# Order of piece loading and gate-projection matmuls in the first column-projection pass of the fused GLA block

A Trainium2 kernel in Tile, reviewed for correctness before it was run.

## The reference

~~~python
import jax, jax.numpy as jnp
from jax import lax
import numpy as np
D_MODEL = 2048
BATCH = 1
SEQ = 256
DEPTH = 1
GLA_HEADS = 4
GLA_KEY_DIM = D_MODEL // 2
GLA_VALUE_DIM = D_MODEL
GLA_HEAD_K = GLA_KEY_DIM // GLA_HEADS
GLA_HEAD_V = GLA_VALUE_DIM // GLA_HEADS
GK_RANK = 16
GATE_LOGIT_NORMALIZER = 16.0
CHUNK = 64
CONV_WIDTH = D_MODEL
CONV_K = 3
FFN_HIDDEN = ((8 * D_MODEL + 3 * 256 - 1) // (3 * 256)) * 256
EPS = 1e-6
IN_SPLITS = [
    GLA_KEY_DIM,
    GLA_KEY_DIM,
    GLA_VALUE_DIM,
    GLA_VALUE_DIM,
    GK_RANK,
    CONV_WIDTH,
    CONV_WIDTH,
    CONV_WIDTH,
    D_MODEL,
    D_MODEL,
]
IN_COLS = int(sum(IN_SPLITS))
SPLIT_IDX = [int(i) for i in np.cumsum(IN_SPLITS)[:-1]]
kernel_name = "hybrid_gla_shortconv_gated_merge"
def rmsnorm(x, w):
    xf = x.astype(jnp.float32)
    y = xf * lax.rsqrt(jnp.mean(xf * xf, axis=-1, keepdims=True) + EPS)
    return (y * w.astype(jnp.float32)).astype(x.dtype)
def gla_chunked(q, k, v, log_g):
    b_, s, h, dk = q.shape
    dv = v.shape[-1]
    n = s // CHUNK
    f32 = jnp.float32
    def chunks(t):
        return t.astype(f32).reshape(b_, n, CHUNK, h, t.shape[-1]).transpose(1, 0, 3, 2, 4)
    qc = chunks(q) * (dk ** -0.5)
    kc = chunks(k)
    vc = chunks(v)
    gc = chunks(log_g)
    bcum = jnp.cumsum(gc, axis=3)
    b_last = bcum[..., -1:, :]
    q_dec = qc * jnp.exp(bcum)
    k_dec = kc * jnp.exp(-bcum)
    k_to_end = kc * jnp.exp(b_last - bcum)
    causal = jnp.tril(jnp.ones((CHUNK, CHUNK), dtype=bool))
    scores = jnp.einsum('nbhik,nbhjk->nbhij', q_dec, k_dec)
    scores = jnp.where(causal, scores, 0.0)
    o_intra = jnp.einsum('nbhij,nbhjv->nbhiv', scores, vc)
    def step(state, inp):
        q_d, k_e, v_n, decay = inp
        o_inter = jnp.einsum('bhik,bhkv->bhiv', q_d, state)
        state = state * decay[:, :, 0, :, None] + jnp.einsum('bhjk,bhjv->bhkv', k_e, v_n)
        return state, o_inter
    state0 = jnp.zeros((b_, h, dk, dv), f32)
    _, o_inter = lax.scan(step, state0, (q_dec, k_to_end, vc, jnp.exp(b_last)))
    o = o_intra + o_inter
    return o.transpose(1, 0, 3, 2, 4).reshape(b_, s, h, dv)
def causal_depthwise_conv(u, w):
    s = u.shape[1]
    up = jnp.pad(u, ((0, 0), (CONV_K - 1, 0), (0, 0)))
    return sum(up[:, j:j + s, :] * w[j] for j in range(CONV_K))
def hybrid_mixer(h, w_in, w_gk_up, b_gk_up, gla_norm_w, conv_w, w_out):
    b_, s, _ = h.shape
    proj = jnp.einsum('bsd,de->bse', h, w_in)
    (q, k, v, g_out, gk_low, gate_b, gate_c, xc, merge_a, merge_b) = jnp.split(proj, SPLIT_IDX, axis=-1)
    gk = jnp.einsum('bsr,rk->bsk', gk_low, w_gk_up) + b_gk_up
    log_g = jax.nn.log_sigmoid(gk.astype(jnp.float32)) / GATE_LOGIT_NORMALIZER
    o = gla_chunked(q.reshape(b_, s, GLA_HEADS, GLA_HEAD_K),
                    k.reshape(b_, s, GLA_HEADS, GLA_HEAD_K),
                    v.reshape(b_, s, GLA_HEADS, GLA_HEAD_V),
                    log_g.reshape(b_, s, GLA_HEADS, GLA_HEAD_K))
    o = rmsnorm(o, gla_norm_w).astype(h.dtype)
    y_a = (o * jax.nn.silu(g_out.reshape(b_, s, GLA_HEADS, GLA_HEAD_V))).reshape(b_, s, GLA_VALUE_DIM)
    y_b = gate_b * causal_depthwise_conv(gate_c * xc, conv_w)
    merged = jax.nn.sigmoid(merge_a) * y_a + jax.nn.sigmoid(merge_b) * y_b
    return jnp.einsum('bse,ed->bsd', merged, w_out)
def swiglu(h, w_gate_up, w_down):
    gu = jnp.einsum('bsd,df->bsf', h, w_gate_up)
    gate, up = jnp.split(gu, [FFN_HIDDEN], axis=-1)
    return jnp.einsum('bsf,fd->bsd', jax.nn.silu(gate) * up, w_down)
def setup_inputs(seed: int = 0) -> dict:
    key = jax.random.key(seed)
    ks = jax.random.split(key, 12)
    f32 = jnp.float32
    nrm = lambda k, shape, scale: jax.random.normal(k, shape, f32) * scale
    return {
        "x": nrm(ks[0], (BATCH, SEQ, D_MODEL), 1.0),
        "mix_norm_w": 1.0 + nrm(ks[1], (DEPTH, D_MODEL), 0.02),
        "w_in": nrm(ks[2], (DEPTH, D_MODEL, IN_COLS), D_MODEL ** -0.5),
        "w_gk_up": nrm(ks[3], (DEPTH, GK_RANK, GLA_KEY_DIM), GK_RANK ** -0.5),
        "b_gk_up": nrm(ks[4], (DEPTH, GLA_KEY_DIM), 0.1),
        "gla_norm_w": 1.0 + nrm(ks[5], (DEPTH, GLA_HEAD_V), 0.02),
        "conv_w": nrm(ks[6], (DEPTH, CONV_K, CONV_WIDTH), CONV_K ** -0.5),
        "w_out": nrm(ks[7], (DEPTH, D_MODEL, D_MODEL), D_MODEL ** -0.5),
        "ffn_norm_w": 1.0 + nrm(ks[8], (DEPTH, D_MODEL), 0.02),
        "w_gate_up": nrm(ks[9], (DEPTH, D_MODEL, 2 * FFN_HIDDEN), D_MODEL ** -0.5),
        "w_down": nrm(ks[10], (DEPTH, FFN_HIDDEN, D_MODEL), FFN_HIDDEN ** -0.5),
        "final_norm_w": 1.0 + nrm(ks[11], (D_MODEL,), 0.02),
    }
def reference(x, mix_norm_w, w_in, w_gk_up, b_gk_up, gla_norm_w, conv_w, w_out,
              ffn_norm_w, w_gate_up, w_down, final_norm_w):
    h = x
    for l in range(DEPTH):
        h = h + hybrid_mixer(rmsnorm(h, mix_norm_w[l]), w_in[l], w_gk_up[l], b_gk_up[l],
                             gla_norm_w[l], conv_w[l], w_out[l])
        h = h + swiglu(rmsnorm(h, ffn_norm_w[l]), w_gate_up[l], w_down[l])
    return rmsnorm(h, final_norm_w)
_drawn_inputs = setup_inputs
def setup_inputs(seed=0):
    import zlib
    import numpy as np
    out = dict(_drawn_inputs(seed))
    spreads = {}
    factors = {'b_gk_up': 4.433, 'gla_norm_w': 8.0, 'ffn_norm_w': 4.424, 'final_norm_w': 2.909}
    for name, (base, spread) in spreads.items():
        noise = np.random.default_rng([zlib.crc32(name.encode()), seed]).standard_normal(out[name].shape)
        drawn = base * np.exp(spread * noise) if base else spread * noise
        out[name] = __import__('jax').numpy.asarray(drawn.astype(out[name].dtype))
    for name, factor in factors.items():
        out[name] = (out[name] * factor).astype(out[name].dtype)
    return out
~~~

## The kernel before

This version read memory that it had not written, or went out of bounds:

~~~text
RuntimeError: Attempt to read data for sbuf tensor gw_108 (id: 8) accessed memory that's partially uninitialized
~~~

~~~python
from contextlib import ExitStack
import concourse.bass as bass
import concourse.tile as tile
from concourse import mybir
from concourse._compat import with_exitstack
from concourse.masks import make_identity
F32 = mybir.dt.float32
F32R = mybir.dt.float32r
I8 = mybir.dt.int8
AF = mybir.ActivationFunctionType
ALU = mybir.AluOpType
AX = mybir.AxisListType
P = 128
T = 256
NT = T // P
D = 2048
KC = D // P
H = 4
DK = 256
DV = 512
C = 64
NCH = T // C
NM = 1024 // P
RANK = 16
FF = 5632
EPS = 1e-6
PIECE = 1024
Q0 = 0
K0 = 1024
V0 = 2048
G0 = 4096
GK0 = 6144
GB0 = 6160
GC0 = 8208
XC0 = 10256
MA0 = 12304
MB0 = 14352
def plan():
    groups = []
    def w_in(key, c0, n):
        groups.append((key, "w_in", 0, KC, c0, n))
    for i in range(H):
        w_in(f"k{i}", K0 + i * 256, 256)
        w_in(f"q{i}", Q0 + i * 256, 256)
        w_in(f"v{i}", V0 + i * 512, 512)
    for i in range(4):
        for name, c0 in (("gc", GC0), ("xc", XC0), ("gb", GB0), ("g", G0), ("ma", MA0), ("mb", MB0)):
            w_in(f"{name}{i}", c0 + i * 512, 512)
    for n in range(4):
        groups.append((f"wo{n}", "w_out", 0, KC, n * 512, 512))
    for half, (f0, f1) in enumerate(HALVES):
        for f in range(f0, f1):
            groups.append((f"fg{f}", "w_gu", 0, KC, f * 512, 512))
            groups.append((f"fu{f}", "w_gu", 0, KC, FF + f * 512, 512))
        for n, (c0, w) in enumerate(DOWN[half]):
            groups.append((f"dn{half}_{n}", "w_dn", f0 * 512, (f1 - f0) * 4, c0, w))
    return groups
HALVES = ((0, 6), (6, 11))
DOWN = (
    ((0, 512), (512, 512), (1024, 512), (1536, 512)),
    ((0, 512), (512, 512), (1024, 512), (1536, 256), (1792, 256)),
)
def piece_list():
    out = []
    for key, mat, r0, nk, c0, w in plan():
        n = PIECE // w
        out.append([(key, mat, r0 + k * P, k, min(n, nk - k), c0, w) for k in range(0, nk, n)])
    first = [p for pair in zip(out[0], out[1]) for p in pair]
    return first + [p for g in out[2:] for p in g]
@with_exitstack
def block_kernel(ctx, tc, x, xt, cols_in, gkw_in, gku_in, gnw, conv_w, finw, w_in, w_out, w_gu, w_dn, out):
    nc = tc.nc
    mats = {"w_in": w_in, "w_out": w_out, "w_gu": w_gu, "w_dn": w_dn}
    const = ctx.enter_context(tc.tile_pool(name="const", bufs=1))
    res = ctx.enter_context(tc.tile_pool(name="res", bufs=1))
    wraw = ctx.enter_context(tc.tile_pool(name="wraw", bufs=4))
    whi = ctx.enter_context(tc.tile_pool(name="whi", bufs=7))
    wlo = ctx.enter_context(tc.tile_pool(name="wlo", bufs=7))
    junk_pool = ctx.enter_context(tc.tile_pool(name="junk", bufs=1))
    small = ctx.enter_context(tc.tile_pool(name="small", bufs=2))
    aT = ctx.enter_context(tc.tile_pool(name="aT", bufs=1))
    pmm = ctx.enter_context(tc.tile_pool(name="pmm", bufs=6, space=bass.MemoryType.PSUM))
    pax = ctx.enter_context(tc.tile_pool(name="pax", bufs=2, space=bass.MemoryType.PSUM))
    LOOK = 6
    stream = piece_list()
    at_matrix = {}
    ready = {}
    hooks = {}
    count = {"loaded": 0, "used": 0, "tick": 0}
    pending = []
    def load_piece():
        i = count["loaded"]
        count["loaded"] += 1
        if i in hooks:
            hooks.pop(i)()
        key, mat, _, k0, n, _, w = stream[i]
        j = at_matrix.get(mat, 0)
        at_matrix[mat] = j + 1
        raw = wraw.tile([P, n, w], F32, tag="raw", name="raw")
        nc.sync.dma_start(raw, mats[mat][j, :, :n * w].rearrange("p (k c) -> p k c", c=w))
        hi = whi.tile([P, n, w], F32R, tag="hi", name="hi")
        nc.scalar.copy(hi, raw)
        lo = wlo.tile([P, n, w], F32R, tag="lo", name="lo")
        nc.vector.tensor_tensor(out=lo, in0=raw, in1=hi.bitcast(F32), op=ALU.subtract)
        ready[(key, k0)] = (hi, lo, n)
    def later(delay, fn):
        pending.append((count["tick"] + delay, fn))
    def tick():
        count["tick"] += 1
        due = [p for p in pending if p[0] <= count["tick"]]
        for p in due:
            pending.remove(p)
            p[1]()
    def take(key, k0):
        while count["loaded"] < len(stream) and count["loaded"] <= count["used"] + LOOK:
            load_piece()
        return ready.pop((key, k0))
    def used(n=1):
        count["used"] += n
        for _ in range(n):
            tick()
    def mm3(ps, sh, sl, mh, ml, first, last):
        nc.tensor.matmul(ps, lhsT=sh, rhs=ml, start=first, stop=False)
        nc.tensor.matmul(ps, lhsT=sl, rhs=mh, start=False, stop=False)
        nc.tensor.matmul(ps, lhsT=sh, rhs=mh, start=False, stop=last)
    def tok_piece(ps, t, piece, k0, nk, ah, al):
        hi, lo, n = piece
        ts = slice(t * P, (t + 1) * P)
        for k in range(n):
            kk = k0 + k
            mm3(ps, ah[:, kk, ts], al[:, kk, ts], hi[:, k, :], lo[:, k, :], kk == 0, kk == nk - 1)
    def mm_tok(key, nk, w, ah, al):
        ps = [pmm.tile([P, w], F32, tag="mm", name=f"{key}_{t}") for t in range(NT)]
        for k0 in range(0, nk, PIECE // w):
            piece = take(key, k0)
            for t in range(NT):
                tok_piece(ps[t], t, piece, k0, nk, ah, al)
            used()
        return ps
    def col_piece(ps, piece, k0, ah, al):
        hi, lo, n = piece
        for m in range(2):
            ms = slice(m * P, (m + 1) * P)
            for k in range(n):
                kk = k0 + k
                mm3(ps[m], hi[:, k, ms], lo[:, k, ms], ah[:, kk, :], al[:, kk, :], kk == 0, kk == KC - 1)
    def mm_cols(keys, ah, al, each=None):
        ps = {key: [pmm.tile([P, T], F32, tag="mm", name=f"{key}_{m}") for m in range(2)] for key in keys}
        for k0 in range(0, KC, 4):
            if each:
                each(k0)
            for key in keys:
                col_piece(ps[key], take(key, k0), k0, ah, al)
                used()
        return [ps[key] for key in keys]
    cols = const.tile([P, 40], F32, name="cols")
    nc.scalar.dma_start(cols, cols_in)
    mixc, bgk, ffc = cols[:, 0:16], cols[:, 16:24], cols[:, 24:40]
    warm = const.tile([P, 512], mybir.dt.bfloat16, name="warm")
    nc.vector.memset(warm, 0.0)
    warm_ps = pax.tile([P, 512], F32, tag="ax", name="warm_ps")
    for i in range(WARM):
        nc.tensor.matmul(warm_ps, lhsT=warm[:, :P], rhs=warm, start=True, stop=True)
    mix = ExitStack()
    mpool = mix.enter_context(tc.tile_pool(name="mpool", bufs=1))
    gla = ExitStack()
    gpool = gla.enter_context(tc.tile_pool(name="gpool", bufs=1))
    gw = gpool.tile([P, KC, P], F32R, tag="bc", name="gw")
    nc.gpsimd.memset(gw.bitcast(F32)[:, :, 32:P], 0.0)
    gkr = gpool.tile([P, KC, RANK], F32, tag="gkr", name="gkr")
    xh = aT.tile([P, KC, T], F32R, tag="ah", name="xh")
    xl = aT.tile([P, KC, T], F32R, tag="al", name="xl")
    def load_x(xs, k0, k1):
        q = k0 - k0 % 4
        nc.sync.dma_start(xs[:, k0 - q:k1 - q, :], xt[:, k0 * T:k1 * T].rearrange("p (k t) -> p k t", t=T))
    def split_x(xs, q):
        for j in range(4):
            k = 4 * q + j
            nc.scalar.activation(xh[:, k, :], xs[:, j, :], AF.Copy, scale=mixc[:, k:k + 1])
            nc.vector.scalar_tensor_tensor(out=xl[:, k, :], in0=xs[:, j, :], scalar=mixc[:, k:k + 1],
                                           in1=xh[:, k, :].bitcast(F32), op0=ALU.mult, op1=ALU.subtract)
    h = res.tile([P, NT, D], F32, name="h")
    xv = x.rearrange("(t p) d -> p t d", p=P)
    def start0():
        xs = wraw.tile([P, 4, T], F32, tag="raw", name="xs")
        load_x(xs, 0, 2)
        nc.scalar.dma_start(gkr, gkw_in.rearrange("p (k r) -> p k r", r=RANK))
        load_x(xs, 2, 4)
        split_x(xs, 0)
        nc.scalar.copy(gw[:, :, 0:RANK], gkr)
        nc.vector.tensor_tensor(out=gw[:, :, RANK:2 * RANK], in0=gkr, in1=gw[:, :, 0:RANK].bitcast(F32),
                                op=ALU.subtract)
    def start(q):
        xs = wraw.tile([P, 4, T], F32, tag="raw", name="xs")
        load_x(xs, 4 * q, 4 * q + 4)
        split_x(xs, q)
    hooks[0] = start0
    for q in range(1, 4):
        hooks[2 * q] = lambda q=q: start(q)
    def square_sum(src, acc):
        junk = junk_pool.tile([P, 512], F32, tag="junk", name="junk")
        nc.scalar.activation(junk[:, :src.shape[-1]], src, AF.Square, accum_out=acc)
    def rstd_of(ss, n, name):
        r = const.tile(list(ss.shape), F32, name=name)
        nc.scalar.activation(r, ss, AF.Sqrt, bias=eps, scale=1.0 / n)
        nc.vector.reciprocal(r, r)
        return r
    def transpose_gain(c0, hi, lo):
        ps = pax.tile([P, 2, T], F32, tag="ax", name="tr")
        for j in range(2):
            for t in range(NT):
                nc.tensor.transpose(out=ps[:, j, t * P:(t + 1) * P],
                                    in_=h[:, t, (c0 + j) * P:(c0 + j + 1) * P], identity=ident)
        for j in range(2):
            c = c0 + j
            nc.scalar.activation(hi[:, c, :], ps[:, j, :], AF.Copy, scale=ffc[:, c:c + 1])
            nc.vector.scalar_tensor_tensor(out=lo[:, c, :], in0=ps[:, j, :], scalar=ffc[:, c:c + 1],
                                           in1=hi[:, c, :].bitcast(F32), op0=ALU.mult, op1=ALU.subtract)
    def transpose_block(src, t, hi, lo, c0):
        ps = pax.tile([P, 4, P], F32, tag="ax", name="trb")
        for j in range(4):
            nc.tensor.transpose(out=ps[:, j, :], in_=src[:, j * P:(j + 1) * P], identity=ident)
        ts = slice(t * P, (t + 1) * P)
        nc.scalar.copy(hi[:, c0:c0 + 4, ts], ps)
        nc.vector.tensor_tensor(out=lo[:, c0:c0 + 4, ts], in0=ps,
                                in1=hi[:, c0:c0 + 4, ts].bitcast(F32), op=ALU.subtract)
    gk_ps = pmm.tile([P, T], F32, tag="mm", name="gk_ps")
    def gk_chunks(k0):
        for k in range(k0, k0 + 4):
            nc.tensor.matmul(gk_ps, lhsT=gw[:, k, :], rhs=xl[:, k, :], start=k == 0, stop=False)
            nc.tensor.matmul(gk_ps, lhsT=gw[:, k, :], rhs=xh[:, k, :], start=False, stop=k == KC - 1)
    take_first = mm_cols(["k0", "q0"], xh, xl, gk_chunks)
    for j in range(4):
        nc.sync.dma_start(h[:, :, j * 512:(j + 1) * 512], xv[:, :, j * 512:(j + 1) * 512])
    ident = const.tile([P, P], F32, name="ident")
    make_identity(nc, ident)
    ones = const.tile([P, P], F32, name="ones")
    nc.gpsimd.memset(ones, 1.0)
    eps = const.tile([P, 1], F32, name="eps")
    nc.gpsimd.memset(eps, EPS)
    gnb = const.tile([P, DV], F32, name="gnb")
    nc.scalar.dma_start(gnb, gnw.to_broadcast([P, DV]))
    maskf = const.tile([P, P], F32, name="maskf")
    nc.gpsimd.affine_select(out=maskf, in_=ones, pattern=[[1, P]], compare_op=ALU.is_ge,
                            fill=0.0, base=0, channel_multiplier=-1)
    mask = const.tile([P, NT, P], I8, name="mask")
    for t in range(NT):
        nc.vector.tensor_copy(mask[:, t, :], maskf)
    restart = const.tile([P, T], F32, name="restart")
    nc.gpsimd.memset(restart, 1.0)
    nc.gpsimd.memset(restart.rearrange("p (n c) -> p n c", c=C)[:, :, 0:1], 0.0)
    ssx4 = const.tile([P, NT, 4], F32, name="ssx4")
    for j in range(4):
        for t in range(NT):
            square_sum(h[:, t, j * 512:(j + 1) * 512], ssx4[:, t, j:j + 1])
    ssx = const.tile([P, NT], F32, name="ssx")
    nc.vector.tensor_reduce(out=ssx, in_=ssx4, axis=AX.X, op=ALU.add)
    r1 = rstd_of(ssx, D, "r1")
    rb = const.tile([P, T], F32, name="rb")
    for t in range(NT):
        spread = small.tile([P, P], F32, tag="spread", name="spread")
        nc.vector.tensor_scalar(out=spread, in0=ones, scalar1=r1[:, t:t + 1], scalar2=None, op0=ALU.mult)
        rb_ps = pax.tile([P, P], F32, tag="ax", name="rb_ps")
        nc.tensor.matmul(rb_ps, lhsT=spread, rhs=ident, start=True, stop=True)
        nc.vector.tensor_copy(rb[:, t * P:(t + 1) * P], rb_ps)
    gku = wraw.tile([P, 1024], F32, tag="raw", name="gku")[0:96, :]
    nc.scalar.dma_start(gku, gku_in)
    gus = gpool.tile([P, NT * DV], F32R, tag="vh", name="gus")[0:96, :]
    nc.scalar.copy(gus, gku)
    nc.vector.tensor_tensor(out=gus[64:96, :], in0=gku[64:96, :], in1=gus[64:96, :].bitcast(F32), op=ALU.subtract)
    gkl = gpool.tile([32, T], F32, tag="gkl", name="gkl")
    nc.vector.tensor_tensor(out=gkl, in0=gk_ps[0:32, :], in1=rb[0:32, :], op=ALU.mult)
    gks = gpool.tile([96, T], F32R, tag="gks", name="gks")
    nc.scalar.copy(gks[0:32, :], gkl)
    nc.vector.tensor_tensor(out=gks[32:64, :], in0=gkl, in1=gks[0:32, :].bitcast(F32), op=ALU.subtract)
    nc.scalar.copy(gks[64:96, :], gkl)
    za = gpool.tile([P, NM, T], F32, tag="ek", name="za")
    zm = gpool.tile([P, NM, T], F32, tag="eq", name="zm")
    def decay_logits(m0):
        zp = pax.tile([P, 2, T], F32, tag="ax", name="zp")
        for j in range(2):
            nc.tensor.matmul(zp[:, j, :], lhsT=gus[:, (m0 + j) * P:(m0 + j + 1) * P], rhs=gks, start=True, stop=True)
        for j in range(2):
            m = m0 + j
            nc.scalar.activation(za[:, m, :], zp[:, j, :], AF.Abs, bias=bgk[:, m:m + 1])
            nc.vector.tensor_scalar(out=zm[:, m, :], in0=zp[:, j, :], scalar1=bgk[:, m:m + 1], scalar2=0.0,
                                    op0=ALU.add, op1=ALU.min)
    bc = gpool.tile([P, NM, T], F32, tag="bc", name="bc")
    eq = gpool.tile([P, NM, T], F32, tag="eq", name="eq")
    ek = gpool.tile([P, NM, T], F32, tag="ek", name="ek")
    exk = gpool.tile([P, NM, P], F32, tag="exk", name="exk")
    exq = gpool.tile([P, NM, P], F32, tag="exq", name="exq")
    def decay_tables():
        nc.scalar.activation(za, za, AF.Sigmoid)
        nc.scalar.activation(za, za, AF.Ln)
        nc.vector.tensor_tensor(out=zm, in0=zm, in1=za, op=ALU.add)
        for m in range(NM):
            nc.vector.tensor_tensor_scan(out=bc[:, m, :], data0=restart, data1=zm[:, m, :],
                                         initial=0.0, op0=ALU.mult, op1=ALU.add)
        s = 1.0 / 16.0
        def ch(n):
            return bc[:, :, n * C:(n + 1) * C]
        def last(n):
            return bc[:, :, (n + 1) * C - 1:(n + 1) * C].to_broadcast([P, NM, C])
        nc.vector.tensor_tensor(out=exk[:, :, 0:C], in0=last(0), in1=ch(0), op=ALU.subtract)
        nc.vector.tensor_tensor(out=exk[:, :, 0:C], in0=exk[:, :, 0:C], in1=last(1), op=ALU.add)
        nc.vector.tensor_tensor(out=exk[:, :, C:P], in0=last(1), in1=ch(1), op=ALU.subtract)
        nc.vector.tensor_copy(exq[:, :, 0:C], ch(2))
        nc.vector.tensor_tensor(out=exq[:, :, C:P], in0=ch(3), in1=last(2), op=ALU.add)
        nc.scalar.activation(exk, exk, AF.Exp, scale=s)
        nc.scalar.activation(exq, exq, AF.Exp, scale=s)
        for n in (0, 2):
            nc.vector.tensor_tensor(out=eq[:, :, n * C:(n + 1) * C], in0=ch(n), in1=last(n), op=ALU.subtract)
            nc.vector.tensor_copy(eq[:, :, (n + 1) * C:(n + 2) * C], ch(n + 1))
        nc.scalar.activation(ek, eq, AF.Exp, scale=-s)
        nc.scalar.activation(eq, eq, AF.Exp, scale=s)
    for i in range(4):
        later(1, lambda i=i: decay_logits(2 * i))
    later(2, decay_tables)
    def decayed(i, kr, qr):
        ms = slice(2 * i, 2 * i + 2)
        for e, r in ((eq, qr), (ek, kr), (exq, qr[:, :, P:T]), (exk, kr[:, :, 0:P])):
            nc.vector.tensor_tensor(out=e[:, ms], in0=e[:, ms], in1=r, op=ALU.mult)
    sc = {}
    def scores(i):
        ps = pax.tile([P, 3, P], F32, tag="ax", name="sc_ps")
        ms = (2 * i, 2 * i + 1)
        for t in range(NT):
            ts = slice(t * P, (t + 1) * P)
            for j, m in enumerate(ms):
                nc.tensor.matmul(ps[:, t, :], lhsT=ek[:, m, ts], rhs=eq[:, m, ts], start=j == 0, stop=j == 1)
        for j, m in enumerate(ms):
            nc.tensor.matmul(ps[:, 2, :], lhsT=exk[:, m, :], rhs=exq[:, m, :], start=j == 0, stop=j == 1)
        raw = gpool.tile([P, 3, P], F32, tag="scr", name="scr")
        nc.gpsimd.memset(raw[:, 0:2, :], 0.0)
        nc.vector.copy_predicated(out=raw[:, 0:2, :], mask=mask, data=ps[:, 0:2, :])
        nc.scalar.copy(raw[:, 2, :], ps[:, 2, :])
        sh = gpool.tile([P, 3, P], F32R, tag="sch", name="sch", bufs=2)
        nc.scalar.copy(sh, raw)
        sl = gpool.tile([P, 3, P], F32R, tag="scl", name="scl", bufs=2)
        nc.vector.tensor_tensor(out=sl, in0=raw, in1=sh.bitcast(F32), op=ALU.subtract)
        sc[i] = (sh, sl)
    o = mpool.tile([P, NT, D], F32, name="o")
    sso = const.tile([P, NT, H], F32, name="sso")
    def attend(i, vh, vl):
        hs = slice(i * DV, (i + 1) * DV)
        sh, sl = sc.pop(i)
        ps = [pax.tile([P, DV], F32, tag="ax", name="o_ps") for t in range(NT)]
        mm3(ps[0], sh[:, 0, :], sl[:, 0, :], vh[:, 0, :], vl[:, 0, :], True, True)
        mm3(ps[1], sh[:, 2, :], sl[:, 2, :], vh[:, 0, :], vl[:, 0, :], True, False)
        mm3(ps[1], sh[:, 1, :], sl[:, 1, :], vh[:, 1, :], vl[:, 1, :], False, True)
        for t in range(NT):
            nc.scalar.copy(o[:, t, hs], ps[t])
            square_sum(o[:, t, hs], sso[:, t, i:i + 1])
    for i in range(H):
        kps, qps = take_first if i == 0 else mm_cols([f"k{i}"], xh, xl) + mm_cols([f"q{i}"], xh, xl)
        kr = gpool.tile([P, 2, T], F32, tag="kr", name="kr", bufs=2)
        qr = gpool.tile([P, 2, T], F32, tag="qr", name="qr", bufs=2)
        for j in range(2):
            nc.vector.tensor_tensor(out=kr[:, j, :], in0=kps[j], in1=rb, op=ALU.mult)
            nc.vector.scalar_tensor_tensor(out=qr[:, j, :], in0=qps[j], scalar=DK ** -0.5, in1=rb,
                                           op0=ALU.mult, op1=ALU.mult)
        later(6 if i == 0 else 1, lambda i=i, kr=kr, qr=qr: decayed(i, kr, qr))
        later(7 if i == 0 else 2, lambda i=i: scores(i))
        vps = mm_tok(f"v{i}", KC, 512, xh, xl)
        vh = gpool.tile([P, NT, DV], F32R, tag="vh", name="vh")
        vl = gpool.tile([P, NT, DV], F32R, tag="vl", name="vl")
        for t in range(NT):
            nc.scalar.activation(vh[:, t, :], vps[t], AF.Copy, scale=r1[:, t:t + 1])
            nc.vector.scalar_tensor_tensor(out=vl[:, t, :], in0=vps[t], scalar=r1[:, t:t + 1],
                                           in1=vh[:, t, :].bitcast(F32), op0=ALU.mult, op1=ALU.subtract)
        later(1, lambda i=i, vh=vh, vl=vl: attend(i, vh, vl))
    ro = []
    later(3, lambda: ro.append(rstd_of(sso, DV, "ro")))
    mh = ml = ew = None
    def conv(i, u, cv):
        cs = slice(i * 512, (i + 1) * 512)
        taps = ew.tile([P, 3, 512], F32, tag="taps", name="taps")
        nc.scalar.dma_start(taps, conv_w[:, :, cs].to_broadcast([P, 3, 512]))
        u1 = ew.tile([P, NT, 512], F32, tag="u1", name="u1")
        u2 = ew.tile([P, NT, 512], F32, tag="u2", name="u2")
        nc.gpsimd.memset(u1[0:1, 0, :], 0.0)
        nc.gpsimd.memset(u2[0:2, 0, :], 0.0)
        nc.scalar.dma_start(u1[1:113, :, :], u[0:112, :, :])
        nc.scalar.dma_start(u1[113:128, :, :], u[112:127, :, :])
        nc.scalar.dma_start(u1[0:1, 1, :], u[127:128, 0, :])
        nc.scalar.dma_start(u2[2:114, :, :], u[0:112, :, :])
        nc.scalar.dma_start(u2[114:128, :, :], u[112:126, :, :])
        nc.scalar.dma_start(u2[0:2, 1, :], u[126:128, 0, :])
        def taps_of(j):
            return taps[:, j:j + 1, :].to_broadcast([P, NT, 512])
        nc.vector.tensor_tensor(out=u2, in0=u2, in1=taps_of(0), op=ALU.mult)
        nc.vector.tensor_tensor(out=u1, in0=u1, in1=taps_of(1), op=ALU.mult)
        nc.vector.tensor_tensor(out=u1, in0=u1, in1=u2, op=ALU.add)
        nc.vector.tensor_tensor(out=cv, in0=u, in1=taps_of(2), op=ALU.mult)
        nc.vector.tensor_tensor(out=cv, in0=cv, in1=u1, op=ALU.add)
    for i in range(4):
        cs = slice(i * 512, (i + 1) * 512)
        gc = mm_tok(f"gc{i}", KC, 512, xh, xl)
        if ew is None:
            gla.close()
            ew = mix.enter_context(tc.tile_pool(name="ew", bufs=1))
            mh = ew.tile([P, KC, T], F32R, name="mh")
            ml = ew.tile([P, KC, T], F32R, name="ml")
        u = ew.tile([P, NT, 512], F32, tag="u", name="u")
        for t in range(NT):
            nc.scalar.activation(u[:, t, :], gc[t], AF.Copy, scale=r1[:, t:t + 1])
        xc = mm_tok(f"xc{i}", KC, 512, xh, xl)
        for t in range(NT):
            nc.vector.scalar_tensor_tensor(out=u[:, t, :], in0=xc[t], scalar=r1[:, t:t + 1], in1=u[:, t, :],
                                           op0=ALU.mult, op1=ALU.mult)
        yb = ew.tile([P, NT, 512], F32, tag="yb", name="yb")
        later(1, lambda i=i, u=u, yb=yb: conv(i, u, yb))
        gb = mm_tok(f"gb{i}", KC, 512, xh, xl)
        for t in range(NT):
            nc.vector.scalar_tensor_tensor(out=yb[:, t, :], in0=gb[t], scalar=r1[:, t:t + 1], in1=yb[:, t, :],
                                           op0=ALU.mult, op1=ALU.mult)
        g = mm_tok(f"g{i}", KC, 512, xh, xl)
        ya = ew.tile([P, NT, 512], F32, tag="ya", name="ya")
        on = ew.tile([P, NT, 512], F32, tag="u2", name="on")
        for t in range(NT):
            nc.scalar.activation(ya[:, t, :], g[t], AF.Sigmoid, scale=r1[:, t:t + 1])
            nc.vector.scalar_tensor_tensor(out=ya[:, t, :], in0=g[t], scalar=r1[:, t:t + 1], in1=ya[:, t, :],
                                           op0=ALU.mult, op1=ALU.mult)
            nc.vector.scalar_tensor_tensor(out=on[:, t, :], in0=o[:, t, cs], scalar=ro[0][:, t, i:i + 1], in1=gnb,
                                           op0=ALU.mult, op1=ALU.mult)
        nc.vector.tensor_tensor(out=ya, in0=ya, in1=on, op=ALU.mult)
        ma = mm_tok(f"ma{i}", KC, 512, xh, xl)
        for t in range(NT):
            nc.scalar.activation(on[:, t, :], ma[t], AF.Sigmoid, scale=r1[:, t:t + 1])
        nc.vector.tensor_tensor(out=ya, in0=ya, in1=on, op=ALU.mult)
        mb = mm_tok(f"mb{i}", KC, 512, xh, xl)
        sb = ew.tile([P, NT, 512], F32, tag="u1", name="sb")
        for t in range(NT):
            nc.scalar.activation(sb[:, t, :], mb[t], AF.Sigmoid, scale=r1[:, t:t + 1])
            nc.vector.tensor_tensor(out=sb[:, t, :], in0=sb[:, t, :], in1=yb[:, t, :], op=ALU.mult)
            nc.vector.tensor_tensor(out=sb[:, t, :], in0=sb[:, t, :], in1=ya[:, t, :], op=ALU.add)
            later(2, lambda i=i, t=t, sb=sb: transpose_block(sb[:, t, :], t, mh, ml, 4 * i))
    hh = aT.tile([P, KC, T], F32R, tag="ah", name="hh")
    hl = aT.tile([P, KC, T], F32R, tag="al", name="hl")
    ssh = const.tile([P, NT, 4], F32, name="ssh")
    for n in range(4):
        cs = slice(n * 512, (n + 1) * 512)
        po = mm_tok(f"wo{n}", KC, 512, mh, ml)
        for t in range(NT):
            nc.vector.tensor_tensor(out=h[:, t, cs], in0=po[t], in1=h[:, t, cs], op=ALU.add)
            square_sum(h[:, t, cs], ssh[:, t, n:n + 1])
        later(1, lambda n=n: transpose_gain(4 * n, hh, hl))
        later(1, lambda n=n: transpose_gain(4 * n + 2, hh, hl))
    r2 = []
    def ffn_rstd():
        s = const.tile([P, NT], F32, name="ssh2")
        nc.vector.tensor_reduce(out=s, in_=ssh, axis=AX.X, op=ALU.add)
        r2.append(rstd_of(s, D, "r2"))
    later(1, ffn_rstd)
    fpool = finb = None
    nd = len(DOWN[1])
    ssf = const.tile([P, NT, nd], F32, name="ssf")
    ov = out.rearrange("(t p) d -> p t d", p=P)
    def finish(t):
        part = const.tile([P, 1], F32, name=f"part{t}")
        nc.vector.tensor_reduce(out=part, in_=ssf[:, t, 0:nd - 1], axis=AX.X, op=ALU.add)
        nc.vector.tensor_scalar(out=part, in0=part, scalar1=1.0 / D, scalar2=EPS, op0=ALU.mult, op1=ALU.add)
        r3 = const.tile([P, 1], F32, name=f"r3_{t}")
        nc.scalar.activation(r3, ssf[:, t, nd - 1:nd], AF.Sqrt, bias=part, scale=1.0 / D)
        nc.vector.reciprocal(r3, r3)
        c0, w = DOWN[1][-1]
        nc.vector.tensor_scalar(out=h[:, t, 0:1024], in0=h[:, t, 0:1024], scalar1=r3, scalar2=None, op0=ALU.mult)
        nc.sync.dma_start(ov[:, t, 0:1024], h[:, t, 0:1024])
        nc.scalar.activation(h[:, t, 1024:c0], h[:, t, 1024:c0], AF.Copy, scale=r3)
        nc.scalar.dma_start(ov[:, t, 1024:c0], h[:, t, 1024:c0])
        nc.vector.scalar_tensor_tensor(out=h[:, t, c0:], in0=h[:, t, c0:], scalar=r3, in1=finb[:, c0:],
                                       op0=ALU.mult, op1=ALU.mult)
        nc.sync.dma_start(ov[:, t, c0:], h[:, t, c0:])
    for half, (f0, f1) in enumerate(HALVES):
        nk = (f1 - f0) * 4
        acth = actl = None
        for f in range(f0, f1):
            pg = mm_tok(f"fg{f}", KC, 512, hh, hl)
            if fpool is None:
                mix.close()
                fpool = ctx.enter_context(tc.tile_pool(name="fpool", bufs=1))
                finb = fpool.tile([P, D], F32, name="finb")
                nc.scalar.dma_start(finb, finw.to_broadcast([P, D]))
            if acth is None:
                acth = fpool.tile([P, 24, T], F32R, tag="acth", name="acth")
                actl = fpool.tile([P, 24, T], F32R, tag="actl", name="actl")
            sg = fpool.tile([P, NT, 512], F32, tag="sg", name="sg", bufs=2)
            for t in range(NT):
                nc.scalar.activation(sg[:, t, :], pg[t], AF.Sigmoid, scale=r2[0][:, t:t + 1])
                nc.vector.scalar_tensor_tensor(out=sg[:, t, :], in0=pg[t], scalar=r2[0][:, t:t + 1],
                                               in1=sg[:, t, :], op0=ALU.mult, op1=ALU.mult)
            pu = mm_tok(f"fu{f}", KC, 512, hh, hl)
            for t in range(NT):
                nc.vector.scalar_tensor_tensor(out=sg[:, t, :], in0=pu[t], scalar=r2[0][:, t:t + 1],
                                               in1=sg[:, t, :], op0=ALU.mult, op1=ALU.mult)
                later(1, lambda f=f, t=t, sg=sg, a=acth, b=actl, f0=f0:
                      transpose_block(sg[:, t, :], t, a, b, 4 * (f - f0)))
        for n, (c0, w) in enumerate(DOWN[half]):
            cs = slice(c0, c0 + w)
            key = f"dn{half}_{n}"
            last = half == 1 and n == nd - 1
            if not last:
                pd = mm_tok(key, nk, w, acth, actl)
            else:
                pd = [pmm.tile([P, w], F32, tag="mm", name=f"{key}_{t}") for t in range(NT)]
                ks = range(0, nk, PIECE // w)
                held = [take(key, k0) for k0 in ks]
            for t in range(NT):
                if last:
                    for k0, piece in zip(ks, held):
                        tok_piece(pd[t], t, piece, k0, nk, acth, actl)
                nc.vector.tensor_tensor(out=h[:, t, cs], in0=pd[t], in1=h[:, t, cs], op=ALU.add)
                if half == 1:
                    square_sum(h[:, t, cs], ssf[:, t, n:n + 1])
                    if not last:
                        nc.vector.tensor_tensor(out=h[:, t, cs], in0=h[:, t, cs], in1=finb[:, cs], op=ALU.mult)
                    else:
                        finish(t)
    assert not pending and not ready and count["loaded"] == len(stream)
WARM = 12
_OUTS = [((256, 2048), "float32")]
def _layout(inputs):
    import numpy as np
    f = {k: np.asarray(v)[0] for k, v in inputs.items() if k != "final_norm_w"}
    x = np.ascontiguousarray(f["x"])
    arrays = {
        "x": x,
        "xt": x.T.reshape(KC, P, T).transpose(1, 0, 2).reshape(P, KC * T),
        "cols": np.concatenate(
            [f["mix_norm_w"].reshape(KC, P).T, f["b_gk_up"].reshape(NM, P).T, f["ffn_norm_w"].reshape(KC, P).T], axis=1
        ),
        "gkw": f["w_in"][:, GK0:GK0 + RANK].reshape(KC, P, RANK).transpose(1, 0, 2).reshape(P, KC * RANK),
        "gku": np.concatenate([f["w_gk_up"]] * 6, axis=0),
        "gnw": f["gla_norm_w"].reshape(1, DV),
        "conv_w": f["conv_w"].reshape(1, 3, D),
        "finw": np.asarray(inputs["final_norm_w"]).reshape(1, D),
    }
    sources = {"w_in": f["w_in"], "w_out": f["w_out"], "w_gu": f["w_gate_up"], "w_dn": f["w_down"]}
    pieces = piece_list()
    for mat, w in sources.items():
        mine = [p for p in pieces if p[1] == mat]
        packed = np.empty((len(mine), P, PIECE), w.dtype)
        for j, (_, _, r0, _, n, c0, width) in enumerate(mine):
            block = w[r0:r0 + n * P, c0:c0 + width].reshape(n, P, width).transpose(1, 0, 2)
            packed[j] = block.reshape(P, PIECE)
        arrays[mat] = packed
    return {k: np.ascontiguousarray(a) for k, a in arrays.items()}
def kernel(**inputs):
    import numpy as _np
    import concourse.bacc as _bacc
    import concourse.tile as _tile
    from concourse import mybir as _mybir
    from concourse.bass_utils import run_bass_kernel_spmd as _run
    nc = _bacc.Bacc("TRN2", target_bir_lowering=False, num_devices=1)
    arrays, args = {}, []
    for name, a in _layout(inputs).items():
        arrays[f"in_{name}_dram"] = a
        args.append(nc.dram_tensor(f"in_{name}_dram", a.shape, _mybir.dt.from_np(a.dtype), kind="ExternalInput").ap())
    for i, (shape, dtype) in enumerate(_OUTS):
        dt = _mybir.dt.from_np(_np.dtype(dtype))
        args.append(nc.dram_tensor(f"out_{i}_dram", shape, dt, kind="ExternalOutput").ap())
    with _tile.TileContext(nc) as tc:
        block_kernel(tc, *args)
    r = _run(nc, [arrays], core_ids=[0])
    return r.results[0]["out_0_dram"].reshape(1, T, D)
~~~

## The change

The first projection pass computes k0 and q0 and folds in the low-rank gate projection, four contraction chunks at a time. The loop now takes the weight piece before it calls the per-step callback. The first `take` runs the start hooks that load and split x and fill the gate weights, so `gk_chunks` follows the code that writes its operands. The callback still runs once per `k0`, on the first key only.

~~~diff
--- before.py
+++ after.py
@@ -146,12 +146,13 @@
                 mm3(ps[m], hi[:, k, ms], lo[:, k, ms], ah[:, kk, :], al[:, kk, :], kk == 0, kk == KC - 1)
     def mm_cols(keys, ah, al, each=None):
         ps = {key: [pmm.tile([P, T], F32, tag="mm", name=f"{key}_{m}") for m in range(2)] for key in keys}
         for k0 in range(0, KC, 4):
-            if each:
-                each(k0)
             for key in keys:
-                col_piece(ps[key], take(key, k0), k0, ah, al)
+                piece = take(key, k0)
+                if each and key == keys[0]:
+                    each(k0)
+                col_piece(ps[key], piece, k0, ah, al)
                 used()
         return [ps[key] for key in keys]
     cols = const.tile([P, 40], F32, name="cols")
     nc.scalar.dma_start(cols, cols_in)
~~~

## The check

The check is the build for the chip, then a run in the instruction-level simulator with its race detector on. The run must end, and the outputs must be finite and agree with the reference within bounds. The ways it can end:

A. it passes
B. a data race: two accesses to the same memory (SBUF, PSUM or DRAM) that nothing orders, a PSUM bank conflict among them
C. a semaphore race: a wait that different increments can meet, or an increment or clear that is not ordered with a wait and can change what the wait sees
D. deadlock or hang: instructions wait on each other for ever, whether the build finds the cycle, the simulator stops, or the run times out
E. NaN or inf turns up in an output or on the way
F. wrong values: finite, but they differ from the reference by more than the check allows
G. a read of memory that was never written or still holds another tile's data, or an access out of bounds
H. the build refuses the kernel: no space, an operand or instruction that the hardware rules do not allow, or a check of the builder such as low-precision accumulation
I. the chip stops the program with an error

## The review, before the run

**Place of least trust: `gw`, `xh` and `xl` against `gk_chunks`.** `gw` has three writers. The gpsimd memset covers columns 32:128. `start0` covers 0:16 with `nc.scalar.copy(gw[:, :, 0:RANK], gkr)` and 16:32 with the vector subtract. Together they cover all 128 columns of all 16 chunks.

`start0` runs only from `hooks[0]`, inside `load_piece`. With `used` = 0, the first `take("k0", 0)` loops while `loaded <= 6`, so it loads pieces 0 to 6. Hooks 0, 2, 4 and 6 all fire there, and all sixteen chunks of `xh` and `xl` are written. `each(0)` now comes after that call. Every operand of the first gate matmul therefore has an earlier writer in trace order, and Tile turns that into a wait. The old order called `each(0)` before any load, which matches the reported error.

**Callback count.** `key == keys[0]` holds once per `k0`, so `gk_chunks` runs for 0, 4, 8 and 12. That gives 32 matmuls, with `start` only on the first and `stop` only on the last. Other `mm_cols` calls pass no callback.

**Weight slots.** At a load, `loaded - used` is at most 6, so at most 7 pieces are live in the 7 slots of `whi` and `wlo`. Taking earlier within a trip does not change this, because `used()` still follows `col_piece`. The final group holds 5 pieces. `wraw` has 4 slots for `xs`, pieces and `gku`; each is released by splits that wait on nothing later.

**PSUM slots.** `gk_ps` plus four k0/q0 tiles make 5 of 6. The two v0 tiles need a seventh. The `gkl`, `kr` and `qr` reads that free the earlier ones are traced before v0, so there is no cycle. `pax` never needs more than two (`o_ps`). Within `sc_ps`, each accumulation group ends before the next `start` clears the bank's bits. The Trainium skill's PSUM page says such a clear leaves data alone.

**Shared tags.**
- `gw` is last read before `bc` is written.
- `gus` is read by `decay_logits` at tick 9, before `vh` is written after tick 16.
- `zm`/`eq` and `za`/`ek` are ordered inside `decay_tables`.
- `xh` is last read in mb3, before `hh` is first written during wo1.

**Delayed work.** For head 0, `decayed` falls at tick 14, `scores` at 15 and `attend` at 17, in that dependency order. `attend(3)` fires on gc0's first tick, before `gla.close()`. The last gain transposes fire on fg0's first tick and write chunks 12 to 15, which are read from the seventh piece on. No closure remains at the final assertion.

**Other first reads.** `u1` and `u2` cover all partitions, including the wrap rows. `scr`, `exk`, `exq`, `mh` and `hh` are fully written. In the second half `acth` leaves chunks 20 to 23 unwritten, but nk is 20.

**Gate numerics.** PSUM rows 0:16 hold W_hi·x and rows 16:32 hold W_lo·x. The 96-row second product adds hi·hi, hi·lo and lo·hi over the repeated `w_gk_up`. `min(z,0)+ln(sigmoid(|z|))` is a stable log-sigmoid. The exponent references (end of chunk 0 or 2) cancel correctly between `eq` and `ek`. Typical exponents are around 3 per chunk, so overflow is not near.

**Layout.** `_layout` packs pieces in `piece_list` order per matrix and `at_matrix` counts the same way. Every piece is exactly 1024 wide.

**Build.** Before `gla` closes, SBUF is about 130 KiB of base pools, 16 for `o` and 58.5 for `gpool`, roughly 205 KiB. The skill's SBUF page gives about 208 usable, so this is tight, but the change allocates nothing. The fp32-view memset into the float32r `gw` is also unchanged. The earlier message reads like a run-time fault, which suggests these already built.

**Races.** Tile orders all tile accesses, and the change adds no manual synchronisation.

Chances: A 86%, B 2%, C 1%, D 2%, E 1%, F 3%, G 3%, H 2%, I 0%.

Forecast: A.

## The result

The version passed the check.

## Why

**The gate matmul and its operands.** The earlier run decides this place. It stopped with "Attempt to read data for sbuf tensor gw_108 (id: 8) accessed memory that's partially uninitialized".

In that code `each(k0)` stood ahead of `take(key, k0)`. On the trip with `k0` = 0, `gk_chunks(0)` was therefore traced while `count["loaded"]` was still 0 and `hooks[0]` had not fired. Only `nc.gpsimd.memset(gw.bitcast(F32)[:, :, 32:P], 0.0)` had written `gw`, so columns 0:32 were empty and "partially" fits exactly. `xl` had no writer at all at that point. The message names only `gw`.

Now `piece = take(key, k0)` comes first. With `used` at 0 and `LOOK = 6`, it loads pieces 0 to 6 and fires hooks 0, 2, 4 and 6. The copy into `gw[:, :, 0:RANK]`, the subtract into `gw[:, :, RANK:2 * RANK]` and all sixteen chunks of `xh` and `xl` precede the first gate matmul in code order. Tile turns these into waits.

The order does not depend on the look-ahead. `piece_list` interleaves k0 and q0, so piece 2q is the k0 piece for `k0` = 4q, and `hooks[2 * q]` fires no later than that take. Waiting for a write traced later is not something Tile does; a read placed first stays first.

**How often the callback runs.** `if each and key == keys[0]:` gives four calls and 32 matmuls. Without the key test, the call moved inside the inner loop would run twice per `k0`. The second `gk_chunks(0)` would restart the sum with `start=k == 0`, and chunks 4 to 15 would then be added twice. On a chip that gives wrong values (not run).

**Open accumulation groups.** `gk_ps` and the four k0/q0 tiles accumulate at the same time. Each has its own `pmm` slot, padded to a bank. The Trainium skill's page on PSUM says a start clears the written bits of a whole bank in the quadrants it touches, so a shared bank would have lost partial sums (not run).

**Weight slots.** At most seven pieces are loaded but not used, against `bufs=7` in `whi` and `wlo`. Taking before the callback keeps that count, since `used()` still follows `col_piece`. The gate matmuls put ahead of `col_piece` on TensorE read start-hook data and the memset columns of `gw`, all traced earlier, and none of those writes waits for a `whi` or `wlo` slot to be freed, so no slot cycle arises.

**The slot shared by `gw` and `bc`.** Both use `tag="bc"` with one slot. The last `gk_chunks` ends within the first projection pass, and `bc` is first written by `decay_tables` at tick 10, after the eight ticks of that pass.

**What the evidence does not settle.** The pass shows no margin for the output bounds. The reading of the old failure rests on one message that names one tensor.

## On a chip

The pass rests on the simulator alone; no chip run is shown, so timing and the float32r products on silicon stay open. The Trainium skill's ScalarE page calls the table budget for square root loose, so the agreement of the four norms that use `AF.Sqrt` with the reference would need its own check on a chip.

## The review in hindsight

The forecast was right. The deciding step was the count "With `used` = 0, the first `take("k0", 0)` loops while `loaded <= 6`", from which all four start hooks fire before `each(0)`. Together with the cover of `gw` as 0:16, 16:32 and 32:128, it explains the old message and why that fault is gone.

The check on `key == keys[0]` also mattered, because moving the call into the inner loop could have doubled it.

One thing was left less general than the code allows. The argument leaned on the look-ahead of six, while the pairing of `hooks[2 * q]` with piece 2q keeps the order for any look-ahead of zero or more. The SBUF estimate of roughly 205 KiB was a fair doubt to raise, and the build closed it.

## What to carry to other kernels

When one call both supplies data and, through hooks, writes other tiles, list every tile it writes and place each reader of those writes after it in code order. Tile orders accesses as traced; it does not move a read behind a write that comes later in the code. When a callback moves into an inner loop, count its calls again, above all where it carries `start` and `stop` flags. A message about a partly unwritten tile is best read by listing each writer's columns and asking which had been traced by then.
